# A change to a kernel

A Trainium2 kernel in raw Bass. Each change is traced through the code before it is run; then its result is given, and at the end why.

## The inputs

From the reference program:

~~~python
D_MODEL = 1024
BATCH = 1
SEQ = 2048
DEPTH = 1
MEM_LEN = 256
SB_HEADS = 4
SB_HEAD_DIM = 128
SB_WIDTH = SB_HEADS * SB_HEAD_DIM
Q_BLOCK = 128
POOL_WINDOWS = (2, 4, 8, 16)
POOL_GROUPS = 4
POOL_GROUP_DIM = 128
POOL_WIDTH = POOL_GROUPS * POOL_GROUP_DIM
LRU_BLOCKS = 8
LRU_BLOCK_DIM = 64
LRU_WIDTH = LRU_BLOCKS * LRU_BLOCK_DIM
CONV_WIDTH = 4
LRU_C = 8.0
XA_HEADS = 4
XA_HEAD_DIM = 128
XA_WIDTH = XA_HEADS * XA_HEAD_DIM
N_BRANCH = 4
BRANCH_WIDTH = 512
DN_ALPHA = (2 * DEPTH) ** 0.25
DN_BETA = (8 * DEPTH) ** -0.25
LN_EPS = 1e-5
SPLIT_SIZES = (SB_WIDTH, SB_WIDTH, SB_WIDTH, SB_WIDTH, POOL_WIDTH, POOL_WIDTH, LRU_WIDTH, LRU_WIDTH, XA_WIDTH, XA_WIDTH, N_BRANCH * D_MODEL)
IN_WIDTH = 10 * 512 + N_BRANCH * D_MODEL
kernel_name = 'hybrid_stickbreak_pool_rglru_memxattn'
_drawn_inputs = setup_inputs
def setup_inputs(seed: int = 0) -> dict:
    key = jax.random.key(seed)
    ks = jax.random.split(key, 20)
    f32 = jnp.float32
    nrm = lambda k, shape, fan_in, mult=1.0: jax.random.normal(k, shape, f32) * (fan_in ** -0.5) * mult
    x = jax.random.normal(ks[0], (BATCH, SEQ, D_MODEL), f32)
    mem = jax.random.normal(ks[1], (BATCH, MEM_LEN, D_MODEL), f32)
    w_in = nrm(ks[2], (DEPTH, D_MODEL, IN_WIDTH), D_MODEL)
    w_pool = nrm(ks[3], (DEPTH, POOL_GROUPS, POOL_GROUP_DIM, POOL_GROUP_DIM), POOL_GROUP_DIM)
    pool_scale = 1.0 + 0.02 * jax.random.normal(ks[4], (DEPTH, POOL_WIDTH), f32)
    conv_w = nrm(ks[5], (DEPTH, CONV_WIDTH, LRU_WIDTH), CONV_WIDTH)
    conv_b = 0.01 * jax.random.normal(ks[6], (DEPTH, LRU_WIDTH), f32)
    w_rg = nrm(ks[7], (DEPTH, LRU_BLOCKS, LRU_BLOCK_DIM, LRU_BLOCK_DIM), LRU_BLOCK_DIM)
    b_rg = 0.01 * jax.random.normal(ks[8], (DEPTH, LRU_WIDTH), f32)
    w_ig = nrm(ks[9], (DEPTH, LRU_BLOCKS, LRU_BLOCK_DIM, LRU_BLOCK_DIM), LRU_BLOCK_DIM)
    b_ig = 0.01 * jax.random.normal(ks[10], (DEPTH, LRU_WIDTH), f32)
    a_c = jax.random.uniform(ks[11], (DEPTH, LRU_WIDTH), f32, minval=0.9, maxval=0.999)
    sig = a_c ** (1.0 / LRU_C)
    lru_L = jnp.log(sig) - jnp.log1p(-sig)
    w_mem_kv = nrm(ks[12], (DEPTH, D_MODEL, 2 * XA_WIDTH), D_MODEL)
    w_branch = nrm(ks[13], (DEPTH, N_BRANCH, BRANCH_WIDTH, D_MODEL), BRANCH_WIDTH, DN_BETA)
    w_out = nrm(ks[14], (DEPTH, D_MODEL, D_MODEL), D_MODEL, DN_BETA)
    ln_g = 1.0 + 0.02 * jax.random.normal(ks[15], (DEPTH, D_MODEL), f32)
    ln_b = 0.02 * jax.random.normal(ks[16], (DEPTH, D_MODEL), f32)
    return {'x': x, 'mem': mem, 'w_in': w_in, 'w_pool': w_pool, 'pool_scale': pool_scale,
            'conv_w': conv_w, 'conv_b': conv_b, 'w_rg': w_rg, 'b_rg': b_rg, 'w_ig': w_ig, 'b_ig': b_ig,
            'lru_L': lru_L, 'w_mem_kv': w_mem_kv, 'w_branch': w_branch, 'w_out': w_out,
            'ln_g': ln_g, 'ln_b': ln_b}
def setup_inputs(seed=0):
    import zlib
    import numpy as np
    out = dict(_drawn_inputs(seed))
    spreads = {}
    factors = {'mem': 6.048,
     'pool_scale': 200.0,
     'conv_b': 200.0,
     'b_rg': 200.0,
     'b_ig': 200.0,
     'w_mem_kv': 5.701,
     'ln_g': 23.431,
     'ln_b': 23.421,
     'conv_w': 25.984,
     'w_rg': 64.0,
     'w_ig': 37.592,
     'lru_L': 44.536}
    for name, (base, spread) in spreads.items():
        noise = np.random.default_rng([zlib.crc32(name.encode()), seed]).standard_normal(out[name].shape)
        drawn = base * np.exp(spread * noise) if base else spread * noise
        out[name] = __import__('jax').numpy.asarray(drawn.astype(out[name].dtype))
    for name, factor in factors.items():
        out[name] = (out[name] * factor).astype(out[name].dtype)
    return out
~~~

## The kernel

This version passes the check below. Parts that the changes do not touch are left out, as marked.

~~~python
from contextlib import ExitStack
import concourse.bass as bass
from concourse import mybir
F32 = mybir.dt.float32
F32R = mybir.dt.float32r
ALU = mybir.AluOpType
ACT = mybir.ActivationFunctionType
AX_X = mybir.AxisListType.X
P = 128
SEQ = 2048
D = 1024
MEM = 256
HALVES = 2
T = SEQ // HALVES
C = 512
NC = T // C
KD = D // P
HEADS = 4
KB = HEADS
NB = 4
FT = D // P
TB = T // P
# ... lines 23 to 34 left out
SQUARE = 32
GROUPS = P // SQUARE
# ... lines 37 to 42 left out
PAIRS = 36
# ... lines 44 to 53 left out
LO_ORDER = ((0, 1, 2, 3, 4, 6, 5, 7, 10, 8, 9, 11, 12, 13), (4, 5, 0, 1, 2, 3, 6, 7, 8, 9, 10, 11, 12, 13))
BLOCKS = C // P
# ... lines 56 to 62 stand in the diff
def wait_if(engine, semaphore, count):
    if count > 0:
        engine.wait_ge(semaphore, count)
def steps_of(half):
    out = []
    for c in range(NC):
        own = half * NC + c
        for k in range(own, -1, -1):
            for j in range(BLOCKS):
                out.append((c, k, j, C - P * (j + 1) if k == own else 0, k == own, k == 0))
    return out
STEPS = [steps_of(h) for h in range(HALVES)]
NS = [len(s) for s in STEPS]
ENDS = [[max(i for i, step in enumerate(s) if step[0] == c) for c in range(NC)] for s in STEPS]
# ... lines 77 to 82 stand in the diff
    return (half * HEADS + h) * ND + sum(step[4] for step in STEPS[half][:s + 1])
def filling(half, h):
# ... lines 85 to 90 left out
def with_values(s):
    return s >= TAIL + 2 and s % BLOCKS in (0, BLOCKS - 1)
def share_of(half, h, s):
    if half and h + 1 == HEADS and 0 < s < 5:
        return 8
    return 1 + (s % BLOCKS == 0) if with_values(s) else 6 if half and s >= NS[half] else 4 if half else 2
# ... lines 97 to 99 left out
    part = sum(share_of(half, h, t) for t in range(min(s + 1, NS[half] + TAIL)))
# ... lines 101 to 106 left out
    for name, first, n in (("head", 0, 0), ("merge", M0, 0), ("pool", POOL0, 1), ("merge", M1, 1), ("lru", LRU0, 2),
                           ("merge", M2, 2), ("xa", XA0, 3), ("merge", M3, 3)):
# ... lines 109 to 111 left out
def build(nc, xt, xrow, memt, w8, w4, wgate, wpool, prm, cst, ln_g, ln_b, out):
    with ExitStack() as ctx:
        base = (nc.sbuf_base + 31) // 32 * 32
        KIB = 1024
        def at(name, kib, shape, dt=F32):
            return nc.alloc_sbuf_tensor_at(name, [P] + shape, dt, offset=base + int(kib * KIB))
        def sem(name):
            return ctx.enter_context(nc.semaphore(name))
        XBH = [at(f"XBH{b}", 8 * PLACE[b], [2, C], F32R) for b in range(NU)]
        XBL = [at(f"XBL{b}", 8 * PLACE[b] + 4, [2, C], F32R) for b in range(NU)]
# ... lines 122 to 125 left out
        SR = at("SR", 138, [2 * KD, P])
        R = 148
        RC = R + 71.25
        Y = [at(f"Y{h}", R + k, [T]) for h, k in enumerate((20, 24, 12, 16))]
        YL = [at(f"YL{h}", R + k, [T], F32R) for h, k in enumerate((20, 24, 12, 16))]
        B = R + 48.03125
        BRAW = [at(f"BRAW{i}", B + 2 * i, [KB, P]) for i in range(2)]
        BH = [at(f"BH{i}", B + 4 + 2 * i, [KB, P], F32R) for i in range(2)]
        BL = [at(f"BL{i}", B + 8 + 2 * i, [KB, P], F32R) for i in range(2)]
        IDENT = at("IDENT", RC + 1, [P])
        NEVER = at("NEVER", RC + 1.5, [P])
        COUNT = at("COUNT", RC + 2, [len(WINDOWS), HALO])
        PRM = at("PRM", RC + 2.25, [KB, P_ALL])
# ... lines 139 to 144 left out
        ST = [at(f"ST{i}", R + 4 * i, [T]) for i in range(3)]
        STL = [at(f"STL{i}", R + 4 * i, [T], F32R) for i in range(3)]
        KHT = [at(f"KHT{i}", R + 12 + 4 * i, [T], F32R) for i in range(2)]
        QH = at("QH", R + 20, [T], F32R)
# ... lines 149 to 160 stand in the diff
        PS = [at(f"PS{i}", R + 32 + 4.0625 * i, [HALO + T]) for i in range(2)]
        PLH = at("PLH", R + 40.125, [T], F32R)
        PLL = at("PLL", R + 44.125, [T], F32R)
        PU = at("PU", R + 48.25, [HALO + T])
        PG = [at(f"PG{i}", R + 52.3125 + 4 * i, [T]) for i in range(2)]
        WPR = at("WPR", R, [HEADS, P])
        WPH = at("WPH", R + 2, [HEADS, P], F32R)
        WPL = at("WPL", R + 28, [HEADS, P], F32R)
        LI_ = [at(f"LI{i}", R + k, [T]) for i, k in enumerate((0, 4, 44.03125))]
        LR_ = [at(f"LR{i}", R + k, [T]) for i, k in enumerate((28, 8, 52.0625))]
        LI, LR = [LI_[i] for i in (0, 1, 0, 2)], [LR_[i] for i in (0, 1, 0, 2)]
        XC = [at(f"XC{i}", R + 32 + 4 * i, [T]) for i in range(2)]
        LU_ = [at(f"LU{i}", R + k, [4 + T]) for i, k in enumerate((48.03125, 40))]
        LG = [at(f"LG{i}", R + 52.0625 + 4 * i, [T]) for i in range(2)]
        LA, LT = at("LA", R + 60.0625, [T]), at("LT", R + 64.0625, [T])
        WGR = at("WGR", R + 68.25, [P])
        XQH = at("XQH", R + 32, [T], F32R)
        PR = [at(f"PR{c}", R + 36 + 4 * c, [C // P, MEM]) for c in range(NC)]
        PTH = [at(f"PTH{c}", R + k, [MEM // P, C], F32R) for c, k in enumerate((44, 60.25))]
        PTL = [at(f"PTL{c}", R + k, [MEM // P, C], F32R) for c, k in enumerate((0, 64.25))]
        XQL = at("XQL", R + 48, [T], F32R)
# ... lines 182 to 184 left out
        PB_LAST = [at(f"PBL{c}", R + k, [C // P * MEM]) for c, k in enumerate((32, 52))]
        KM = [at(f"KM{i}", R + 68.25 + i, [MEM], F32R) for i in range(2)]
        VM = [at(f"VM{i}", R + k, [MEM // P, P], F32R) for i, k in enumerate((70.25, 28))]
        WO = [[at(f"WO{i}H", 32 * i, [KD, C], F32R), at(f"WO{i}L", 32 * i + 16, [KD, C], F32R)] for i in range(2)]
        MERGED = at("MERGED", 64, [FT, T])
        MH = [at(f"MH{i}", 96 + 4 * i, [KD, P], F32R) for i in range(2)]
        ML = [at(f"ML{i}", 104 + 4 * i, [KD, P], F32R) for i in range(2)]
        LNG = at("LNG", R + 28, [D])
        LNB = at("LNB", R + 16, [D])
        RES = [at(f"RES{i}", R + k, [D]) for i, k in enumerate((20, 64.25, 24))]
        OR = [at(f"OR{i}", k, [KD, P]) for i, k in enumerate((112, 116, 120, 134, 124, 138, 128, 142))]
# ... lines 196 to 198 left out
        MW = at("MW", 32, [MEM_TILES, KD, P])
        MRAW = at("MRAW", R + 8, [KD, MEM])
        KMA = [at(f"KMA{i}", R + 24 + 4 * i, [HEADS, MEM], F32R) for i in range(2)]
# ... lines 202 to 208 stand in the diff
        km_keep = nc.dram_tensor("km_keep", (2, P, HEADS * MEM), F32).ap()
        vm_keep = nc.dram_tensor("vm_keep", (2, P, HEADS * MEM), F32).ap()
# ... lines 211 to 213 left out
        ZZ, JX, AO = bank("ZZ", 2), bank("JX"), bank("AO", 2)
        Z0, Z1, ACC, OB = ZZ[:, 0:C], ZZ[:, C:2 * C], AO[:, 0:C], AO[:, C:2 * C]
        ZB, TB_ = [Z0, Z1], [JX, ACC]
        BR = [[Z0, Z1], [ACC, OB]]
        KBANK = [ACC, OB, JX, J[2]]
        ROWS = J + [JX, Z0, Z1, ACC, OB]
        LAST_ROWS = [ROWS[7], ROWS[0]]
# ... lines 221 to 226 left out
        m_in, mw_first = [sem(f"m_in{i}") for i in range(4)], sem("mw_first")
        mv_first, mv_second = sem("mv_first"), sem("mv_second")
# ... lines 229 to 239 stand in the diff
        sig, sil, y_f, y_hi, y_lo = sem("sig"), sem("sil"), sem("y_f"), sem("y_hi"), sem("y_lo")
        b_raw, b_hi, b_lo = [sem(f"b_raw{i}") for i in range(2)], sem("b_hi"), sem("b_lo")
# ... lines 242 to 259 left out
        o_out = [sem(f"o_out{i}") for i in range(3)]
# ... lines 261 to 266 left out
        def y_count(half, n, h=KB):
            return half * NB * KB * NC + (n * KB + h) * NC
        def f_count(half, n, f=FT):
            return (half * NB + n) * FT + f
        def add_count(half, n, f=FT):
# ... lines 272 to 300 left out
        def places(half, of):
            return of[half], of[half + 1], of[(half + 2) % 3]
# ... lines 303 to 316 left out
        def _(sp):
# ... lines 318 to 332 left out
            def keep_queries(g):
                hh = g // PAIRS * HEADS + g % PAIRS // 2
                sp.wait_ge(ad_done, 4 * g + 2)
                sp.dma_start(pk_q[hh // HEADS, hh % HEADS], places(hh // HEADS, ST)[0][:]).then_inc(q_kept, 16)
            def keep_keys(g):
                half, h = g // PAIRS, g % PAIRS // 2
                hh = half * HEADS + h
                for part, of in enumerate((KHT[h % 2], places(half, STL)[1])):
                    sp.wait_ge(k_lo, hh + 1)
                    sp.dma_start(pk_k[h, :, half * NC:(half + 1) * NC, part, :],
                                 of[:].bitcast(F32).rearrange("p (c n) -> p c n", n=C)).then_inc(k_kept, 16)
# ... lines 344 to 353 stand in the diff
                    sp.wait_ge(k_kept, 32 * (half * HEADS + h + 1))
                wait_if(sp, z_done, BLOCKS * (n - 1))
                sp.dma_start(KC[n % 2][:].bitcast(F32), pk_k[h, :, k ^ 1]).then_inc(k_in[n % 2], 16)
# ... lines 357 to 370 stand in the diff
                head = l < 2 * HEADS
                if i == 1 and l + 1 < PAIRS and g != PAIRS:
# ... lines 373 to 381 left out
            def pair(g, after={}, first=0):
                for i in range(first, PIECES):
# ... lines 384 to 386 left out
            def attention(half, h):
                ns, fill = NS[half], beside(half, h)
                for g, i in fill[:filled(half, h, -1)]:
                    piece(g, i)
                for s in range(ns + TAIL + 1):
                    if s == ns + 1 and h + 1 == HEADS:
# ... lines 393 to 397 left out
                    if s == 1 and h in (1, 2):
                        sp.wait_ge(y_f, y_count(half, 0, h))
# ... lines 400 to 407 stand in the diff
                        load_k(half, h + 1, s - ns)
                    if s:
# ... lines 410 to 437 left out
            def order_gates(half, h):
# ... lines 439 to 447 left out
                first, second = Y[HEADS - 1][:], XC[(h + 1) % 2][:]
# ... lines 449 to 468 left out
            def move_blocks(half, h):
# ... lines 470 to 473 left out
                for c in range(NC):
                    sp.wait_ge(pb_kept[c], 16 * (hh + 1))
                    rows = pk_t[c].rearrange("(i r) (g x) -> g r i x", i=GROUPS, g=GROUPS)
                    for g in range(GROUPS):
                        to = PR[c][SQUARE * g:SQUARE * (g + 1)].rearrange("p t m -> p (t m)")
# ... lines 479 to 627 left out
        def _(pe):
            def pass3(to, w, x, first):
                (wh, wl), (xh, xl) = w, x
                nc.tensor.matmul(to, wh, xh, start=first, stop=True, skip_group_check=True)
                nc.tensor.matmul(to, wh, xl, start=False, stop=True, skip_group_check=True)
                return nc.tensor.matmul(to, wl, xh, start=False, stop=True, skip_group_check=True)
# ... lines 634 to 639 left out
            def piece(g, i, ks=(0, 1)):
# ... lines 641 to 669 left out
                to, w, w0 = ((a, ONE, 0), (c, SUMMED, 0), (d, ONE, 4), (a, SUMMED, 4), (c, SUMMED, 8), (a, SUMMED, 12),
                             (d, TWO, 0))[i // 2]
                mm = block_product(to, w, w0 + i % 2 * 2, i, i in (0, 2, 4, 12), ks)
# ... lines 673 to 681 left out
            for h in range(HEADS):
                pe.wait_ge(big_raw[h] if h else mw_first, 16)
                for k in range(KD):
# ... lines 685 to 688 left out
                    mm = nc.tensor.matmul(KBANK[h][:, 0:MEM], MW[:, h, k, :], MRAW[:, k, :], start=k == 0,
                                          stop=k == KD - 1)
                mm.then_inc(mk_done, 1)
            def memory_all_values(m, ks):
                to = BR[0][m][:].rearrange("p (h d) -> p h d", h=HEADS)
                for k in ks:
                    if m == 0 and k in (0, KD // 2):
                        pe.wait_ge(mv_second if k else mv_first, 16 * HEADS)
                    mm = nc.tensor.matmul(to, MRAW[:, k, m * P:(m + 1) * P], MW[:, HEADS:, k, :], start=k == 0,
                                          stop=k == KD - 1)
                if ks.stop == KD:
                    mm.then_inc(mv_done, 1)
            def scores(half, h, s):
                gs = first_step(half, h) + s
                c, k, j, a, diag, end = STEPS[half][s]
                n = gs // BLOCKS
# ... lines 705 to 711 left out
                wait_if(pe, scan_done, gs - 1)
                q = slice(c * C + j * P, c * C + (j + 1) * P)
                pass3(ZB[gs % 2][:, 0:C - a], (QH[:, q], QL[:, q]), (KC[n % 2][:, 0, a:C], KC[n % 2][:, 1, a:C]), True
                      ).then_inc(z_done, 1)
            def turned(half, h, s):
                gs = first_step(half, h) + s
# ... lines 718 to 726 stand in the diff
                n, gp = first_group(half, h) + i // 2, 2 * first_group(half, h) + i
                c, k, j, a, diag, end = STEPS[half][2 * i]
# ... lines 729 to 739 stand in the diff
                ns, fill = NS[half], filling(half, h)
                for g, i in fill[:filled(half, h, -1)]:
                    piece(g, i)
                for s in range(ns + TAIL + 1):
                    if s < ns:
                        scores(half, h, s)
                    first = with_values(s) and s < ns + TAIL and s % BLOCKS != 0
                    if first:
                        values(half, h, 2 * ((s - TAIL - 2) // BLOCKS))
                    for k in range(halves_filled(half, h, s - 1), halves_filled(half, h, s)):
                        piece(*fill[k // 2], (k % 2,))
                    if with_values(s) and s < ns + TAIL and not first:
                        values(half, h, 2 * ((s - TAIL - 2) // BLOCKS) + 1)
                    if 0 <= s - TURN < ns:
                        turned(half, h, s - TURN)
            def branch(half, n, i):
                for p in range(2):
# ... lines 757 to 759 left out
                    for k in range(KB):
                        if f == 0:
                            pe.wait_ge(y_lo, (half * NB + n) * KB + k + 1)
                        for m, (w, y) in enumerate(((BH, YH), (BH, YL), (BL, YH))):
                            for c in range(NC):
                                mm = nc.tensor.matmul(BR[p][c][:], w[p][:, k, :], y[k][:, c * C:(c + 1) * C],
                                                      start=(k == 0 and m == 0), stop=(k == KB - 1 and m == 2))
                    mm.then_inc(branch_done, 1)
# ... lines 768 to 775 left out
            def mixing(half, h):
# ... lines 777 to 780 left out
                for c in range(NC):
                    s = slice(c * C, (c + 1) * C)
                    mm = pass3([Z0, Z1][c][:], (WPH[:, h, :], WPL[:, h, :]), (PLH[:, s], PLL[:, s]), True)
                mm.then_inc(mix_done, 1)
            def gates(half, h):
# ... lines 786 to 791 left out
                for c in range(NC):
                    for b in range(2):
                        rows = slice(b * P // 2, (b + 1) * P // 2)
                        mm = nc.tensor.matmul(BR[b][c][:], WGR[rows, :], XC[h % 2][rows, c * C:(c + 1) * C], start=True,
# ... lines 796 to 798 left out
            def memory_scores(half, h):
# ... lines 800 to 805 left out
                for c in range(NC):
                    for t in range(C // P):
                        q = slice(c * C + t * P, c * C + (t + 1) * P)
                        to = BR[c][t // 2][:, (t % 2) * MEM:(t % 2 + 1) * MEM]
                        mm = pass3(to, (XQH[:, q], XQL[:, q]), (KM[0][:], KM[1][:]), True)
# ... lines 811 to 822 left out
            for half in range(HALVES):
# ... lines 824 to 845 left out
                def part_of(t, part, ks):
                    to = ROWS[(2 * t + part) % 8]
                    for k in ks:
                        mm = pass3(to[:], (MH[t % 2][:, k, :], ML[t % 2][:, k, :]), (WO[part][0][:, k, :],
# ... lines 850 to 874 left out
                def last_quarter(e):
                    s, (hi, lo) = slice(e * QUARTER, (e + 1) * QUARTER), WO[1]
                    for k in range(KD):
                        mm = pass3(LAST_ROWS[e][:, 0:QUARTER], (MH[(TB - 1) % 2][:, k, :], ML[(TB - 1) % 2][:, k, :]),
# ... lines 879 to 892 left out
        def _(act):
# ... lines 894 to 897 left out
            def first_tile(g):
# ... lines 899 to 902 left out
                nc.scalar.copy(WH1[:], RAW[0][:]).then_inc(w_hi, 1)
            def sums_of(g, second):
# ... lines 905 to 907 left out
                nc.scalar.copy(WHS[:, k, :], SR[:, k, :]).then_inc(w_hi, 1)
            def second_tile(g):
                act.wait_ge(w_raw[1], 16 * (g + 1))
                wait_if(act, pr_done, PRODUCTS * g)
                nc.scalar.copy(WH2[:], RAW[1][:, 4:8, :]).then_inc(w_hi, 1)
# ... lines 913 to 917 left out
            def room(g, p):
                kind, n, i = stage_of(g)
                half = g // PAIRS
                if kind == "head":
                    hh = half * HEADS + i // 2
# ... lines 923 to 935 stand in the diff
                    if i == 0:
                        if half and not p:
                            act.wait_ge(q_kept, 16 * HEADS * (half + 1))
# ... lines 939 to 951 stand in the diff
                elif kind == "merge":
                    gates_read(half, n - 1, 2 * i + p + 4)
# ... lines 954 to 980 left out
            def shared(g, p, c, bank, made):
                act.wait_ge(pr_done, PRODUCTS * g + made)
                nc.scalar.copy(dest(g)[p][:, c * C:(c + 1) * C], J[(g + bank) % 2][:]).then_inc(cp_done, 1)
            def piece(g, i):
# ... lines 985 to 1003 left out
                elif i == 9 and not last and not quiet(g + 1):
# ... lines 1005 to 1016 stand in the diff
                if h >= 2:
# ... lines 1018 to 1020 left out
                nc.scalar.copy(KHT[h % 2][:], places(half, ST)[1][:]).then_inc(k_hi, 1)
            def pair(g, after={}, first=0):
                for i in range(first, PIECES):
# ... lines 1024 to 1030 left out
            def unit_hi(half, u):
                raw, hi, lo = unit(half, u)
# ... lines 1033 to 1081 left out
            def shares(half, h, s):
                gs = first_step(half, h) + s
                c, k, j, a, diag, end = STEPS[half][s]
# ... lines 1085 to 1094 left out
                nc.scalar.activation(SHARE[gs % 2][:, 0:n], ZB[gs % 2][:, 0:n], ACT.Sigmoid).then_inc(share_done, 1)
            def turned_hi(half, h, s):
                gs = first_step(half, h) + s
                c, k, j, a, diag, end = STEPS[half][s]
                n = j + 1 if diag else BLOCKS
                act.wait_ge(wt_done, gs + 1)
                wait_if(act, pv_done, gs // 2 - 1)
                nc.scalar.copy(WTH[:, gs // 2 % 2, 0:n, j % 2 * P:(j % 2 + 1) * P], TB_[gs % 2][:, 0:n * P].rearrange("p (b q) -> p b q", q=P)
                               ).then_inc(wt_hi, 1)
            def load_queries(half, h):
                act.wait_ge(q_kept, 16 * (half * HEADS + h + 1))
                wait_if(act, z_done, first_step(half, h))
                if h == 0:
                    act.wait_ge(x_lo, NU * (half + 1))
                    act.wait_ge(mk_kept, 64)
                    wait_if(act, o_out[2], 16 * 2 * half)
                act.dma_start(QR[:], pk_q[half, h]).then_inc(q_in, 16)
            def split_queries(half, h):
                act.wait_ge(q_in, 16 * (half * HEADS + h + 1))
                if h == 0:
                    wait_if(act, o_out[0], 16 * 3 * half)
                nc.scalar.mul(QH[:], QR[:], SCALE).then_inc(q_hi, 1)
            def attention(half, h):
                ns, fill = NS[half], beside(half, h)
# ... lines 1119 to 1121 left out
                act.wait_ge(k_kept, 32 * (half * HEADS + h + 1))
                silu_of(half, 0, h, half * PAIRS + 2 * h + 1, places(half, ST)[0][:])
# ... lines 1124 to 1133 stand in the diff
                        for g, i in fill[filled(half, h, s - 2):filled(half, h, s - 1)]:
                            piece(g, i)
            def split_b(half, n, f):
# ... lines 1137 to 1144 left out
                nc.scalar.copy(BH[f % 2][:], BRAW[f % 2][:]).then_inc(b_hi, 1)
# ... lines 1146 to 1149 left out
            def split_y(half, n, heads=range(KB)):
# ... lines 1151 to 1157 left out
                for h in heads:
                    nc.scalar.copy(YH[h][:], Y[h][:]).then_inc(y_hi, 1)
# ... lines 1160 to 1373 left out
        def _(dve):
# ... lines 1375 to 1380 left out
            def unit_lo(half, u):
                raw, hi, lo = unit(half, u)
# ... lines 1383 to 1421 left out
            def turn_values(g):
# ... lines 1423 to 1425 left out
                _, to, v = places(g // PAIRS, ST)
                for c in range(NC):
# ... lines 1428 to 1438 stand in the diff
                dve.wait_ge(w_hi, 4 * g + 1)
                wait_if(dve, a_lo, g)
                k = slice(parts[0] * 4, parts[-1] * 4 + 4)
                low = V_.tensor_tensor(WL1[:, k, :], RAW[0][:, k, :], WH1[:, k, :].bitcast(F32), ALU.subtract)
                if parts[-1]:
                    low.then_inc(a_lo, 1)
            def rest_of_sums(g, second):
# ... lines 1446 to 1449 left out
                V_.tensor_tensor(WLS[:, k, :], SR[:, k, :], WHS[:, k, :].bitcast(F32), ALU.subtract).then_inc(s_lo, 1)
            def rest_of_second(g):
                dve.wait_ge(w_hi, 4 * g + (4 if sums_first(g) else 3))
                V_.tensor_tensor(WL2[:], RAW[1][:, 4:8, :], WH2[:].bitcast(F32), ALU.subtract).then_inc(t_lo, 1)
            def rest_keys(g):
# ... lines 1455 to 1457 left out
                V_.tensor_tensor(places(half, STL)[1][:], places(half, ST)[1][:], KHT[h % 2][:].bitcast(F32), ALU.subtract
                                 ).then_inc(k_lo, 1)
            def piece(g, i):
# ... lines 1461 to 1469 left out
                    rest_of_first(g + 1)
                if i == 9 and quiet(g + 1):
# ... lines 1472 to 1479 stand in the diff
                    if i in after:
                        after[i]()
            def silu(half, n, h, raw):
                dve.wait_ge(sig, (half * NB + n) * KB + h + 1)
                y = Y[h if n else 2 + h % 2][:]
                V_.scalar_tensor_tensor(y, y, 1.0, raw, ALU.add, ALU.mult).then_inc(sil, 1)
            def keys_rest(h):
                dve.wait_ge(mk_hi, h + 1)
                V_.tensor_tensor(by_group(KMA[1][:, h, :]), by_tile(KBANK[h][:, 0:MEM]),
                                 by_group(KMA[0][:, h, :].bitcast(F32)), ALU.subtract).then_inc(mk_free, 1)
            def first_sums(second):
                a11, a12, a21, a22 = RAW[0][:, 0:4], RAW[0][:, 4:8], RAW[1][:, 0:4], RAW[1][:, 4:8]
                if not second:
# ... lines 1493 to 1495 left out
                    V_.tensor_tensor(SR[:, 4:8], SR[:, 0:4], a11, ALU.subtract).then_inc(s_raw, 1)
                    dve.wait_ge(s_raw, 2)
                    V_.tensor_tensor(SR[:, 8:12], a12, SR[:, 4:8], ALU.subtract).then_inc(s_raw, 1)
                else:
                    V_.tensor_tensor(SR[:, 12:16], a11, a21, ALU.subtract).then_inc(s_raw, 1)
# ... lines 1501 to 1527 left out
            def decay_rates():
# ... lines 1529 to 1539 left out
                link(V_.tensor_tensor(acc, acc, t, ALU.mult))
                link(V_.tensor_scalar(acc, acc, -2.0 * LRU_C, None, ALU.mult))
                link(V_.tensor_scalar(e, L, 0.0, LRU_C, ALU.min, ALU.mult))
                link(V_.tensor_tensor(PRM[:, :, P_NSP], acc, e, ALU.add))
                link(V_.tensor_scalar(PRM[:, :, P_NSPH], PRM[:, :, P_NSP], 0.5, None, ALU.mult))
                link(V_.tensor_scalar(PRM[:, :, P_BR:P_BI + 1], PRM[:, :, P_BR:P_BI + 1], 0.5, None, ALU.mult))
                link(V_.memset(HSTATE[:], 0.0))
            def masked(half, h, s):
                gs = first_step(half, h) + s
                a = STEPS[half][s][3]
                dve.wait_ge(z_done, gs + 1)
                z = ZB[gs % 2][:, 0:P]
                V_.tensor_tensor(z, z, NEVER[:], ALU.add).then_inc(z_masked, 1)
            def remainder(half, h, s):
# ... lines 1554 to 1565 stand in the diff
                c, k, j, a, diag, end = STEPS[half][s]
                n, p, q = j + 1 if diag else BLOCKS, gs // 2 % 2, slice(j % 2 * P, (j % 2 + 1) * P)
                if h == 0 and s < 2:
                    wait_if(dve, o_out[1], 16 * 3 * half)
                dve.wait_ge(wt_hi, gs + 1)
                wait_if(dve, pv_done, gs // 2 - 1)
                V_.tensor_tensor(WTL[:, p, 0:n, q], TB_[gs % 2][:, 0:n * P].rearrange("p (b q) -> p b q", q=P),
                                 WTH[:, p, 0:n, q].bitcast(F32), ALU.subtract).then_inc(wt_lo, 1)
            def output(half, h, c):
                dve.wait_ge(pv_done, 2 * (first_group(half, h) + (ENDS[half][c] + 1) // BLOCKS))
                dve.wait_ge(sil, half * NB * KB + h + 1)
                y = Y[2 + h % 2][:, c * C:(c + 1) * C]
                V_.tensor_tensor(y, OB[:], y, ALU.mult).then_inc(y_f, 1)
# ... lines 1579 to 1582 left out
            def attention(half, h):
                ns, fill = NS[half], beside(half, h)
                rest_queries(half, h)
                if h == 0:
                    V_.memset(KEEP[:, :, 0:1], 1.0).then_inc(ones_made, 1)
                if h:
                    output(half, h - 1, 1)
                silu(half, 0, h, places(half, ST)[0][:])
                for g, i in fill[:filled(half, h, -1)]:
                    piece(g, i)
                for s in range(ns + TAIL + 1):
                    if 1 <= s <= ns:
                        remainder(half, h, s - 1)
                    if s < ns and STEPS[half][s][4]:
                        masked(half, h, s)
# ... lines 1598 to 1605 stand in the diff
                        piece(g, i)
            def gated(half, n, f):
# ... lines 1608 to 1611 left out
                for c in range(NC):
                    s = slice(c * C, (c + 1) * C)
                    to = GT[f % 4][:, s] if n else MB[f % 2][:, s]
                    mm = V_.scalar_tensor_tensor(to, GT[f % 4][:, s], 1.0, BR[f % 2][c][:], ALU.add, ALU.mult)
                mm.then_inc(mu_done, 1)
            def add(half, n, f):
# ... lines 1618 to 1622 left out
                to = MERGED[:, f, :] if n == NB - 1 and f >= KEPT else MB[f % 2][:]
                V_.tensor_tensor(to, MB[f % 2][:], GT[f % 4][:], ALU.add).then_inc(merged, 1)
            def rest_y(half, n, heads=range(KB)):
                for h in heads:
                    dve.wait_ge(y_hi, (half * NB + n) * KB + h + 1)
                    V_.tensor_tensor(YL[h][:], Y[h][:], YH[h][:].bitcast(F32), ALU.subtract).then_inc(y_lo, 1)
# ... lines 1629 to 1663 left out
            def rest_out(half, k):
                s = slice((k % 4) * P, (k % 4 + 1) * P)
                hi, lo = (w[:, :, s] for w in WO[k // 4])
                dve.wait_ge(wo_hi, FT * half + k + 1)
                V_.tensor_tensor(lo, OR[k][:], hi.bitcast(F32), ALU.subtract).then_inc(wo_dve, 1)
            def windows(half, h, levels):
# ... lines 1670 to 1679 left out
                for m in levels:
                    if m <= h:
                        cur, nxt, lo, sh = PS[(m + 1) % 2] if m else PU, PS[m % 2], (2 << m) - 1, 1 << m
# ... lines 1683 to 1922 left out
        def _(pool):
# ... lines 1924 to 1979 left out
            def pair(g, after={}, first=0):
                for i in range(first, PIECES):
# ... lines 1982 to 1984 left out
            def weights(half, h, s):
                gs = first_step(half, h) + s
                c, k, j, a, diag, end = STEPS[half][s]
# ... lines 1988 to 1994 stand in the diff
                for g, i in fill[:filled(half, h, -1)]:
                    piece(g, i)
                for s in range(ns + TAIL + 1):
                    if 1 <= s <= ns:
# ... lines 1999 to 2002 left out
            def rest_b(half, n, f):
# ... lines 2004 to 2006 left out
                G_.tensor_tensor(BL[f % 2][:], BRAW[f % 2][:], BH[f % 2][:].bitcast(F32), ALU.subtract).then_inc(b_lo, 1)
# ... lines 2008 to 2041 left out
            def rest_out(half, k):
                s = slice((k % 4) * P, (k % 4 + 1) * P)
                hi, lo = (w[:, :, s] for w in WO[k // 4])
# ... lines 2045 to 2134 left out
~~~

## The check

Each version is built for the chip and then run in the instruction-level simulator with its race detector on. The run must end, and the outputs must be finite and agree with the reference within bounds. A version can fail by a data race, a semaphore race, a deadlock, NaN or inf, wrong values, a read of memory that it has not written, or a refusal by the build. The simulator fills memory that was never written with NaN and refuses most reads of bytes that still belong to an earlier tile.

## Change 1, to the kernel above

~~~diff
--- before.py
+++ after.py
@@ -56,7 +56,8 @@
 HALF = C // 2
 KEPT = 4
 LAST, QUARTER = 896, D // 4
-TURN, TAIL = 3, 5
+TURN, SPLIT, TAIL = 2, 4, 5
+SLOTS, SHIFTS = 3, 5
 LEAD = ((4, 4, 4, 4), (4, 2, 2, 2))
 AHEAD, BESIDE = 6, 3
 PROMPT = (4, 5, 8, 9)
@@ -77,6 +78,9 @@
 ND = NC * BLOCKS
 def first_step(half, h):
     return half * HEADS * NS[0] + h * NS[half]
+def rest_place(half, s):
+    c, k, j, a, diag, end = STEPS[half][s]
+    return SHIFTS - (s - (ENDS[half][c - 1] + 1 if c else 0)) // SLOTS + a
 def first_group(half, h):
     return first_step(half, h) // BLOCKS
 def diagonals(half, h, s):
@@ -149,12 +153,13 @@
         QL = at("QL", R + 24, [T], F32R)
         QR = at("QR", R + 24, [T])
         SHARE = [at(f"SHARE{i}", R + 28 + 2 * i, [C]) for i in range(2)]
-        REST = at("REST", R + 32, [BLOCKS, C + 2])
-        WTH = at("WTH", R + 40.03125, [2, BLOCKS, HALF], F32R)
-        KC = [at(f"KC{i}", R + 48.03125 + 4 * i, [2, C], F32R) for i in range(2)]
-        KEEP = at("KEEP", R + 56.03125, [2, C + 2])
-        WTL = at("WTL", R + 60.0625, [2, BLOCKS, HALF], F32R)
-        VC = at("VC", R + 68.0625, [2, P, BLOCKS], F32R)
+        REST = at("REST", R + 32, [SLOTS, SHIFTS + C + 1])
+        VRAW = at("VRAW", R + 38.09375, [C])
+        WTH = at("WTH", R + 40.09375, [2, BLOCKS, HALF], F32R)
+        KC = [at(f"KC{i}", R + 48.09375 + 4 * i, [2, C], F32R) for i in range(2)]
+        KEEP = at("KEEP", R + 56.09375, [2, C + 2])
+        WTL = at("WTL", R + 60.125, [2, BLOCKS, HALF], F32R)
+        VC = at("VC", R + 68.125, [BLOCKS, 2, P], F32R)
         GT = [ST[1], ST[2], ST[0], at("GT3", R + 28, [T])]
         YH = [at(f"YH{h}", R + k, [T], F32R) for h, k in enumerate((40, 32, 36, 44))]
         MB = [at(f"MB{i}", R + 60.25 + 4 * i, [T]) for i in range(2)]
@@ -202,7 +207,7 @@
         VMA = [at(f"VMA{i}", R + k, [HEADS, MEM // P, P], F32R) for i, k in enumerate((16, 64.25))]
         pk_q = nc.dram_tensor("pk_q", (HALVES, HEADS, P, T), F32).ap()
         pk_k = nc.dram_tensor("pk_k", (HEADS, P, SEQ // C, 2, C), F32).ap()
-        pk_v = nc.dram_tensor("pk_v", (HEADS, 2, P, SEQ // P, P), F32).ap()
+        pk_v = nc.dram_tensor("pk_v", (HEADS, P, SEQ // P, P), F32).ap()
         pk_y = nc.dram_tensor("pk_y", (2, P, T), F32).ap()
         pk_t = nc.dram_tensor("pk_t", (NC, P, C // P * MEM), F32).ap()
         pk_m = nc.dram_tensor("pk_m", (FT, P, T), F32).ap()
@@ -229,11 +234,11 @@
         mk_hi, mk_kept = sem("mk_hi"), sem("mk_kept")
         mk_done, mk_free, mv_done, mv_free = sem("mk_done"), sem("mk_free"), sem("mv_done"), sem("mv_free")
         q_kept, k_kept, y_kept = sem("q_kept"), sem("k_kept"), sem("y_kept")
-        v_kept = [sem("v_hi_kept"), sem("v_lo_kept")]
+        v_kept = sem("v_kept")
         k_hi, k_lo, q_in, q_hi, q_lo = sem("k_hi"), sem("k_lo"), sem("q_in"), sem("q_hi"), sem("q_lo")
         k_in, v_in = [sem(f"k_in{i}") for i in range(2)], sem("v_in")
         y_back = sem("y_back")
-        v_tr, v_hi, v_blk = sem("v_tr"), sem("v_hi"), sem("v_blk")
+        v_tr, vc_hi, vc_lo = sem("v_tr"), sem("vc_hi"), sem("vc_lo")
         z_done, z_masked, share_done = sem("z_done"), sem("z_masked"), sem("share_done")
         scan_done, w_done, ones_made = sem("scan_done"), sem("w_done"), sem("ones_made")
         wt_done, wt_hi, wt_lo, pv_done = sem("wt_done"), sem("wt_hi"), sem("wt_lo"), sem("pv_done")
@@ -344,10 +349,9 @@
             def keep_values(g):
                 half, h = g // PAIRS, g % PAIRS // 2
                 hh = half * HEADS + h
-                for part, of in ((1, places(half, STL)[1]), (0, places(half, STL)[2])):
-                    sp.wait_ge(v_blk, hh + 1)
-                    sp.dma_start(pk_v[h, part, :, half * TB:(half + 1) * TB],
-                                 of[:].bitcast(F32).rearrange("p (b m) -> p b m", m=P)).then_inc(v_kept[part], 16)
+                sp.wait_ge(v_tr, NC * (hh + 1))
+                sp.dma_start(pk_v[h, :, half * TB:(half + 1) * TB, :],
+                             places(half, ST)[1][:].rearrange("p (b m) -> p b m", m=P)).then_inc(v_kept, 16)
             def load_k(half, h, i):
                 n, k = first_group(half, h) + i, STEPS[half][BLOCKS * i][1]
                 if i == 0:
@@ -357,14 +361,11 @@
             def load_v(half, h, i):
                 n, k = first_group(half, h) + i, STEPS[half][BLOCKS * i][1]
                 if i == 0:
-                    for kept in v_kept:
-                        sp.wait_ge(kept, 16 * (half * HEADS + h + 1))
-                    if h == 0:
-                        wait_if(sp, o_out[1], 16 * 3 * half)
-                wait_if(sp, pv_done, 2 * n)
+                    sp.wait_ge(v_kept, 16 * (half * HEADS + h + 1))
+                wait_if(sp, vc_lo, n)
                 for q in range(GROUPS):
-                    rows = pk_v[h, :, :, GROUPS * (k ^ 1) + q].rearrange("s (i x) m -> x (s i) m", i=GROUPS)
-                    to = VC[SQUARE * q:SQUARE * (q + 1)].bitcast(F32).rearrange("x s (i r) b -> x (s i) (r b)", i=GROUPS)
+                    rows = pk_v[h, :, GROUPS * (k ^ 1) + q].rearrange("(i x) m -> x i m", i=GROUPS)
+                    to = VRAW[SQUARE * q:SQUARE * (q + 1)].rearrange("x (i m) -> x i m", i=GROUPS)
                     sp.dma_start(to, rows).then_inc(v_in, 16)
             def piece(g, i):
                 half, l = g // PAIRS, g % PAIRS
@@ -400,8 +401,8 @@
                         sp.dma_start(pk_y[h - 1], Y[h + 1][:]).then_inc(y_kept, 16)
                     if s == 1:
                         load_v(half, h, 0)
-                    elif BLOCKS < s <= ns and s % BLOCKS == 0:
-                        load_v(half, h, s // BLOCKS - 1)
+                    elif BLOCKS < s < ns and s % BLOCKS == BLOCKS - 1:
+                        load_v(half, h, s // BLOCKS)
                     if BLOCKS <= s and s % BLOCKS == 0 and s + BLOCKS < ns:
                         load_k(half, h, s // BLOCKS + 1)
                     if s in (ns, ns + 1) and h + 1 < HEADS:
@@ -718,9 +719,9 @@
                 c, k, j, a, diag, end = STEPS[half][s]
                 pe.wait_ge(w_done, gs + 1)
                 wait_if(pe, wt_lo, gs - 1)
-                n = C - a
+                n, first = C - a, rest_place(half, s)
                 for b in range(n // P):
-                    w = REST[:, j, n - P * (b + 1):n - P * b]
+                    w = REST[:, gs % SLOTS, first + n - P * (b + 1):first + n - P * b]
                     mm = nc.tensor.transpose(TB_[gs % 2][:, b * P:(b + 1) * P], w, IDENT[:])
                 mm.then_inc(wt_done, 1)
             def values(half, h, i):
@@ -729,11 +730,11 @@
                 if diag and j == 0:
                     wait_if(pe, y_f, y_count(half, 0, h) + c)
                 pe.wait_ge(wt_lo, 2 * (gp + 1))
-                pe.wait_ge(v_in, 16 * GROUPS * (n + 1))
+                pe.wait_ge(vc_lo, n + 1)
                 blocks = j + 2 if diag else BLOCKS
                 for b in range(blocks):
                     q = P if diag and b == j + 1 else 0
-                    mm = pass3(OB[:, j * P + q:j * P + HALF], (VC[:, 0, :, BLOCKS - 1 - b], VC[:, 1, :, BLOCKS - 1 - b]),
+                    mm = pass3(OB[:, j * P + q:j * P + HALF], (VC[:, BLOCKS - 1 - b, 0, :], VC[:, BLOCKS - 1 - b, 1, :]),
                                (WTH[:, gp % 2, b, q:HALF], WTL[:, gp % 2, b, q:HALF]), diag and j == 0 and b == 0)
                 mm.then_inc(pv_done, 1)
             def attention(half, h):
@@ -923,13 +924,13 @@
                     if half and i < 2:
                         act.wait_ge(x_lo, NU * half + (LO_ORDER[half].index(T1 + 1) + 1 if i == 0 else NU))
                     if i % 2 == 0 and p:
-                        wait_if(act, v_kept[1], 16 * hh)
+                        wait_if(act, v_kept, 16 * hh)
                     elif i % 2 == 0 and i:
                         act.wait_ge(sil, half * NB * KB + i // 2)
                     elif i % 2 and p:
                         act.wait_ge(q_kept, 16 * (hh + 1))
                     elif i % 2:
-                        wait_if(act, v_kept[0], 16 * hh)
+                        wait_if(act, v_tr, NC * hh)
                 elif kind == "merge" and i >= 2:
                     gates_read(half, n, 2 * i + p - 4)
                 elif kind == "merge" and n == 0:
@@ -939,13 +940,13 @@
                             act.wait_ge(sil, half * NB * KB + HEADS)
                         elif half or not p:
                             act.wait_ge(k_kept, 32 * HEADS * (half + 1))
-                            act.wait_ge(v_kept[1], 16 * HEADS * (half + 1))
+                            act.wait_ge(v_kept, 16 * HEADS * (half + 1))
                         else:
-                            act.wait_ge(v_kept[0], 16 * HEADS * (half + 1))
+                            act.wait_ge(v_tr, NC * HEADS * (half + 1))
                     elif p:
                         act.wait_ge(w_done, S_END[half])
                     elif half:
-                        act.wait_ge(v_kept[0], 16 * HEADS * (half + 1))
+                        act.wait_ge(v_tr, NC * HEADS * (half + 1))
                     else:
                         act.wait_ge(q_kept, 16 * HEADS * (half + 1))
                         act.wait_ge(sil, half * NB * KB + HEADS)
@@ -1005,12 +1006,13 @@
                     sums_of(g + 1, False)
                 elif i == 11:
                     shared(g, 1, 0, 0, 6)
-                if g % PAIRS < 2 * HEADS and g % 2 and i == 10:
-                    values_hi(g)
-            def values_hi(g):
-                hh = g // PAIRS * HEADS + g % PAIRS // 2
-                act.wait_ge(v_tr, NC * (hh + 1))
-                nc.scalar.copy(places(g // PAIRS, STL)[2][:], places(g // PAIRS, ST)[1][:]).then_inc(v_hi, 1)
+            def values_hi(half, h, i):
+                n = first_group(half, h) + i
+                act.wait_ge(v_in, 16 * GROUPS * (n + 1))
+                wait_if(act, pv_done, 2 * n)
+                if h == 0 and i == 0:
+                    wait_if(act, o_out[1], 16 * 3 * half)
+                nc.scalar.copy(VC[:, :, 0, :], VRAW.rearrange("p (m b) -> p b m", b=BLOCKS)).then_inc(vc_hi, 1)
             def split_keys(g):
                 half, h = g // PAIRS, g % PAIRS // 2
                 act.wait_ge(ad_done, 4 * g)
@@ -1124,10 +1126,12 @@
                 for g, i in fill[:filled(half, h, -1)]:
                     piece(g, i)
                 for s in range(ns + TAIL + 1):
-                    if 0 <= s - TURN - 1 < ns:
-                        turned_hi(half, h, s - TURN - 1)
+                    if 0 <= s - SPLIT < ns:
+                        turned_hi(half, h, s - SPLIT)
                     if s < ns:
                         shares(half, h, s)
+                    if TAIL < s < ns + BLOCKS and s % BLOCKS == 2:
+                        values_hi(half, h, s // BLOCKS - 1)
                     if s == ns and h + 1 < HEADS:
                         load_queries(half, h + 1)
                     if s:
@@ -1428,11 +1432,11 @@
                     t = slice(c * C, (c + 1) * C)
                     V_.transpose(to[:, t].rearrange("p (q x b) -> p b q x", q=GROUPS, b=BLOCKS),
                                  v[:, t].rearrange("p (b n) -> p b n", b=BLOCKS)).then_inc(v_tr, 1)
-            def rest_values(g):
-                hh = g // PAIRS * HEADS + g % PAIRS // 2
-                dve.wait_ge(v_hi, hh + 1)
-                _, lo, hi = places(g // PAIRS, STL)
-                V_.tensor_tensor(lo[:], places(g // PAIRS, ST)[1][:], hi[:].bitcast(F32), ALU.subtract).then_inc(v_blk, 1)
+            def values_lo(half, h, i):
+                n = first_group(half, h) + i
+                dve.wait_ge(vc_hi, n + 1)
+                V_.tensor_tensor(VC[:, :, 1, :], VRAW.rearrange("p (m b) -> p b m", b=BLOCKS), VC[:, :, 0, :].bitcast(F32),
+                                 ALU.subtract).then_inc(vc_lo, 1)
             def rest_of_first(g, parts=(0, 1)):
                 if g > GLAST:
                     return
@@ -1472,8 +1476,6 @@
                     rest_of_sums(g + 1, False)
                 if l < 2 * HEADS and l % 2 and i == 10:
                     turn_values(g)
-                if l < 2 * HEADS and l % 2 and i == 12:
-                    rest_values(g)
             def pair(g, after={}, first=0):
                 for i in range(first, PIECES):
                     piece(g, i)
@@ -1554,12 +1556,14 @@
                 gs = first_step(half, h) + s
                 c, k, j, a, diag, end = STEPS[half][s]
                 dve.wait_ge(share_done, gs + 1)
-                n, before = C - a, C - STEPS[half][s - BLOCKS][3]
+                n, before = C - a, rest_place(half, s - BLOCKS) + C - STEPS[half][s - BLOCKS][3]
                 if h == 0 and s < 2:
                     dve.wait_ge(ones_made, half + 1)
-                wait_if(dve, wt_done, gs - BLOCKS + 1)
-                V_.tensor_tensor_scan(REST[:, j, 0:n + 1], KEEP[:, gs % 2, 0:n + 1], ZB[gs % 2][:, 0:1].broadcast_to([P, n + 1]),
-                                      1.0 if diag else REST[:, j, before:before + 1], ALU.mult, ALU.bypass
+                wait_if(dve, wt_done, gs - SLOTS + 1)
+                first = rest_place(half, s)
+                V_.tensor_tensor_scan(REST[:, gs % SLOTS, first:first + n + 1], KEEP[:, gs % 2, 0:n + 1],
+                                      ZB[gs % 2][:, 0:1].broadcast_to([P, n + 1]),
+                                      1.0 if diag else REST[:, (gs - BLOCKS) % SLOTS, before:before + 1], ALU.mult, ALU.bypass
                                       ).then_inc(scan_done, 1)
             def turned_lo(half, h, s):
                 gs = first_step(half, h) + s
@@ -1598,8 +1602,10 @@
                     pieces = fill[filled(half, h, s - 2):filled(half, h, s - 1)] if s else []
                     while pieces and pieces[0][1] in PROMPT:
                         piece(*pieces.pop(0))
-                    if 0 <= s - TURN - 1 < ns:
-                        turned_lo(half, h, s - TURN - 1)
+                    if 0 <= s - SPLIT < ns:
+                        turned_lo(half, h, s - SPLIT)
+                    if TAIL < s < ns + BLOCKS and s % BLOCKS == 2:
+                        values_lo(half, h, s // BLOCKS - 1)
                     if s == ENDS[half][0] + TAIL + 1:
                         output(half, h, 0)
                     for g, i in pieces:
@@ -1988,7 +1994,8 @@
                 n = C - a
                 pool.wait_ge(share_done, gs + 1)
                 pool.wait_ge(scan_done, gs + 1)
-                w = REST[:, j, 0:n]
+                first = rest_place(half, s)
+                w = REST[:, gs % SLOTS, first:first + n]
                 G_.tensor_tensor(w, w, SHARE[gs % 2][:, 0:n], ALU.mult).then_inc(w_done, 1)
             def attention(half, h):
                 ns, fill = NS[half], beside(half, h)
~~~

### Trace

1. Diff, in order.
- Constants: `TURN` 3→2, `SPLIT=4`, `SLOTS=3`, `SHIFTS=5`.
- New `rest_place`.
- Layout: `REST` becomes 3×518 words, `VRAW` is new, `WTH`, `KC`, `KEEP`, `WTL` and `VC` move, and `VC` becomes [4,2,128].
- `pk_v` loses its hi/lo dimension.
- Semaphores: `v_kept` is now single; `v_hi`, `v_blk` go; `vc_hi`, `vc_lo` come.
- SP: `keep_values`, `load_v` and its call steps.
- PE: `turned`, `values`.
- ACT: `room` waits, `values_hi` per group, loop indices.
- DVE: `values_lo`, `remainder`, loop indices.
- Pool: `weights` indexing.

2. Layout in KiB past R. `REST` is 3·518·4 = 6216 bytes, 32 to 38.070. `VRAW` is 38.09375 to 40.09375. `WTH` ends at 48.09375, the `KC` pair at 56.09375, `KEEP` (4112 bytes) at 60.109, `WTL` is 60.125 to 68.125, `VC` ends at 72.125. `IDENT` starts at 72.25. Within attention nothing overlaps. Whether an unprinted object lies between 72.0625 and 72.125 is not shown.

3. Does a three-slot ring destroy the carry that is wanted four steps later? Inside one `c`, with local step u, the carry of u-4 sits at shift(u-4)+512, because `a` cancels in `rest_place + C - a`. Slot (gs-4)%3 equals (gs-1)%3, so scan u-1 has rewritten it. Its shift is exactly one lower, since u-4 and u-1 differ by 3. Its last written column is shift(u-4)-1+512, one below the carry. Pool writes only n columns and stays lower still. First trip with a carry, u=4: carry at 5+512=517, and u=3 has shift 4 and ends at 516. Middle, u=9: the carry of u=5 is at 4+512, and u=8 (shift 3) ends at 515. Last, u=15: shift 0, the carry of u=11 is at 2+512=514, and u=14 (shift 1) ends at 513. The largest index, 517, fits the width of 518.

4. Slot reuse: `wait_if(dve, wt_done, gs - SLOTS + 1)` requires the transposes through gs-3, the slot's former user. That transpose waited for `w_done`, which itself waited for `scan_done`, so the carry's own write at gs-4 is also complete. At gs=2 no wait is needed because slot 2 is new; across heads gs continues.

5. Does the tighter wait deadlock? Scan gs, in DVE iteration gs+1, needs transpose gs-3, which PE issues in iteration gs-1. That transpose needs `w_done` for gs-3 and `wt_lo` ≥ gs-4, which is `turned_lo(gs-5)`, DVE iteration gs-1. Every requirement is an earlier iteration. PE `scores(s)` already waits for scan s-2, so `turned(s-2)` adds Pool's multiplication and its own `wt_lo` wait. `TB_` banks are reused at distance two: transpose gs needs `wt_lo` ≥ gs-1, covering gs-2.

6. `SPLIT` keeps the hi and lo work at s-4. `values` 0 at s=7 needs `wt_lo` 2, from DVE iteration 5. `values` 1 at s=8 needs 4, from iteration 7. `WTH` and `WTL` keep their `pv_done` guards.

7. V layout. `VRAW[32q+x, 128i+m]` receives partition 32i+x of block 4(k^1)+q. The old view wrote the same flat position of (i r, b). `"p (m b) -> p b m"` then gives `VC[:, b, part, m]`, and PE reads `VC[:, BLOCKS-1-b, part, :]`, the same numbers as before, as contiguous stationary columns. ACT and DVE both read SBUF here, which is legal, and the split arithmetic is unchanged. `VRAW.rearrange` is called without `[:]`; the printed code shows no other such call on an allocated tensor, so this is a small build risk.

8. Group handshakes. SP loads i=0 at s=1, then s=7, 11 for ns=12 (i=1,2), and up to s=27 for ns=28 (i=6). ACT and DVE split at s=6, 10, 14, and for ns=28 up to 30. `load_v` waits `vc_lo` ≥ n, so both readers of `VRAW` have finished. `values_hi` waits `v_in` 64(n+1), with no later load in flight, and `pv_done` 2n, so PE has left `VC`. DVE follows through `vc_hi`, PE through `vc_lo`. For i=2 with ns=12: load at 11 after the split of iteration 10, split at 14, use at 15. Group 1's split needs `values` 1 from PE iteration 8, before iteration 10. No cycle appears.

9. Removed waits. `o_out[1]` for `VC` against `RES1` (ends 68.25) reappears in `values_hi` before the first ACT write, and DVE inherits it. ST: raw V is stored from place 1, so overwriting K there waits `v_kept` 16·hh. Place 2 is read only by the transposes, so it waits `v_tr` 2·hh. Merge in half 0: `GT0`=ST1 waits K and V kept, `GT1`=ST2 waits `v_tr` 8. In half 1: `GT1`=ST2 waits kept, `GT2`=ST0 waits `v_tr` 16. All match.

10. Is `VRAW` free in half 1? Its bytes were, among others, `YH2`/`YH0` and `PR`. V of head 0 needs x of half 1, whose `x_lo` waits stand in `room`. The `XBH` tiles appear to share bytes with `WO`/`MERGED`, but `PLACE` is not printed. After attention, y_f of the last head implies `pv_done` and hence `vc_lo`; `split_y`'s waits are left out.

11. New seams against fixed objects: `BRAW0` starts at 48.03125, and `WTH` now runs 64 bytes past that. These bytes hold columns 240 to 255 of `WTH[:, 1, 3]`, live until the last `values`. Formerly that load met only `KC0`, for which a `z_done` wait would suffice; now it needs `pv_done`. The wait of the `BRAW` load, and its place on SP, are left out, so the suspicion stays open. `BH0` at 52.03 already met `KC1`, whose last use comes after `KC0`'s. `MB0` at 60.25 met `WTL` before.

12. The ring, the shifted carry, the handshakes and the layout of V all close. The riskiest closed access is the carry read, closed by `rest_place` falling one column per three steps. The open danger is the 64-byte seam of step 11, which would be a race, but no printed line establishes it. The forecast is a pass, with a race as the main alternative.

Verdict before the run: it passes the check (chance of passing: 62 in 100).

### Result

The version failed with a data race.

~~~text
RaceCondition: Single-core race (core 0)
WRITE(BRAW0_102) without proper synchronization with prior op READ(WTH_133) which is DVE instruction #245, but this WRITE is only synchronized with DVE instructions through #243. The current op is SDMA packets on HWDGE queue of SP (qSPDynamicHW) engines 0,1,2,3,4,5,6,7,8,9,10,11,12,13,14,15 (#126 on engine 0).
Prior Instruction I-19280 : DVE TensorTensor wait:S[pv_done]>=20 out=[dt.float32r@WTL_137_set+1152:[[2048, 128], [256, 4], [1, 128]]] in=[dt.float32@AO_set:[[1024, 128], [1, 512]], dt.float32@WTH_133_set+1152:[[2048, 128], [256, 4], [1, 128]]] op=AluOpType.subtract  update:S[wt_lo]++1
Current Instruction I-448 :  SP DMACopy out=[dt.float32@BRAW0_102_set:[[512, 128], [1, 512]]] in=[dt.float32@w4_set:[[512, 128], [1, 512]]] queue=qSPDynamicHW mode=Copy oob_is_err=True cce_op=AluOpType.bypass single_packet=False ant_dge_precooked=True  update:S[b_raw0]+=16
~~~

## Trying a fix

Step 11 found this: `BRAW0` starts at 48.03125, while `WTH` now ends at 48.09375. The SP write is ordered only through DVE #243; DVE #245 reads `WTH`+1152, the odd-`j` half of buffer 1. `B` must follow the moved `KC`; the LRU tiles abutting `B` need 32 bytes more.

~~~diff
--- before.py
+++ after.py
@@ -133,5 +133,5 @@
         Y = [at(f"Y{h}", R + k, [T]) for h, k in enumerate((20, 24, 12, 16))]
         YL = [at(f"YL{h}", R + k, [T], F32R) for h, k in enumerate((20, 24, 12, 16))]
-        B = R + 48.03125
+        B = R + 48.09375
         BRAW = [at(f"BRAW{i}", B + 2 * i, [KB, P]) for i in range(2)]
         BH = [at(f"BH{i}", B + 4 + 2 * i, [KB, P], F32R) for i in range(2)]
@@ -173,10 +173,10 @@
         WPL = at("WPL", R + 28, [HEADS, P], F32R)
         LI_ = [at(f"LI{i}", R + k, [T]) for i, k in enumerate((0, 4, 44.03125))]
-        LR_ = [at(f"LR{i}", R + k, [T]) for i, k in enumerate((28, 8, 52.0625))]
+        LR_ = [at(f"LR{i}", R + k, [T]) for i, k in enumerate((28, 8, 52.09375))]
         LI, LR = [LI_[i] for i in (0, 1, 0, 2)], [LR_[i] for i in (0, 1, 0, 2)]
         XC = [at(f"XC{i}", R + 32 + 4 * i, [T]) for i in range(2)]
         LU_ = [at(f"LU{i}", R + k, [4 + T]) for i, k in enumerate((48.03125, 40))]
-        LG = [at(f"LG{i}", R + 52.0625 + 4 * i, [T]) for i in range(2)]
-        LA, LT = at("LA", R + 60.0625, [T]), at("LT", R + 64.0625, [T])
+        LG = [at(f"LG{i}", R + 52.09375 + 4 * i, [T]) for i in range(2)]
+        LA, LT = at("LA", R + 60.09375, [T]), at("LT", R + 64.09375, [T])
         WGR = at("WGR", R + 68.25, [P])
         XQH = at("XQH", R + 32, [T], F32R)
~~~

Both `BRAW` tiles again lie exactly over `KC0` and both `BH` tiles over `KC1`; `BL` ends at 60.09375, inside `KEEP` and below `WTL` and `MB0`. `LG`, `LR2` and `LA` still abut the weight tiles, and `LT` ends at 68.09375, below `WGR`. The layout left out could hold another neighbour, and the unprinted `split_y` waits could expose a race on `VRAW`, which now lies under `YH2`. These leave a real but smaller risk. Chance of passing: 72 in 100.

The patched version passed the check.

The run confirms that the moved `B` and LRU tiles give no race in the simulator; the patched version was not run on a chip. The patch cures the fault, adds no wait and gives up nothing of the change. No run tested the LRU hunks alone. "`B` must follow the moved `KC`" is too strong: a wait before the load for `WTH`'s last readers would also order it. "Under `YH2`" omits the 96 bytes under `YH0`. "Still abut" is not exact: before the patch `LG0` and `LR2` began 32 bytes past the end of `BRAW1`, and `LA` 32 bytes past the end of `BL1`; only now do they begin exactly at those ends. `LG` and `LR2` also lie over `BH` and `BL` bytes, before the patch and after it.

## Why change 1 failed

The rule that decides the case: engines are ordered with each other only by semaphores, which the Trainium skill's architecture page states; that this DMA, issued by SP, lacks the order against the DVE read comes from the message. Before the change, `WTH` ended exactly at `B`, and the load met `KC0` instead, so it needed no order against `WTH`'s readers.

On a chip (not run) weight bytes could replace `WTH` values still to be read, so the fault is real.

The trace in hindsight. The forecast of the trace was wrong. Step 11 found the exact bytes, "columns 240 to 255 of `WTH[:, 1, 3]`", and the right contrast with `KC0`, then left the suspicion open, and step 12 turned that into a pass. The printed code spoke against this: the diff shifts every attention buffer from `WTH` on while adding no wait for the `BRAW` load and leaving `B` alone.

Step 11 was also incomplete on one other seam. `BH0` at 52.03125 then began inside `KC0`, which ends at 52.09375, and `BL0` at 56.03125 began inside `KC1`, which ends at 56.09375. For `BH0` it argued that `KC1`, met already, is used later than `KC0`, which fits the printed indexing; for `BL0` it named no seam. The patched version removes both. The ring and carry arithmetic of step 3 agrees with the printed code.

To carry over. When a change shifts a run of buffers at fixed addresses, compare each new byte range with every unshifted buffer of the neighbouring phases, above all with those that begin at or past an old end and below the new one. A new byte overlap with no added wait should be taken as a likely race, since the old waits were made for a different neighbour.
